# A change to a kernel

A Trainium2 kernel in raw Bass. Each change is traced through the code before it is run; then its result is given, and at the end why.

## The inputs

From the reference program:

~~~python
D_MODEL = 1024
BATCH = 1
SEQ = 512
DEPTH = 4
DEC_BATCH = 1
DEC_SEQ = 32
PAST_LEN = 256
CHUNK = 64
EPS = 1e-6
NEG_INF = -1e30
MIXER_PATTERN = ('gla', 'band_attn', 'rglru')
GLA_HEADS = 4
GLA_DK = D_MODEL // 2 // GLA_HEADS
GLA_DV = D_MODEL // GLA_HEADS
GLA_GATE_RANK = 16
GLA_GATE_TAU = 16.0
GLA_IN = 2 * GLA_HEADS * GLA_DK + 2 * GLA_HEADS * GLA_DV
ATT_HEADS = 16
ATT_DH = D_MODEL // ATT_HEADS
ATT_PREV_CHUNKS = 8
ATT_BAND = ATT_PREV_CHUNKS * CHUNK
ATT_MAX_REL = 128
LRU_WIDTH = ((4 * D_MODEL // 3 + 255) // 256) * 256
LRU_BLOCKS = 16
LRU_BLOCK = LRU_WIDTH // LRU_BLOCKS
CONV_WIDTH = 4
LRU_C = 8.0
D_FF = ((8 * D_MODEL // 3 + 255) // 256) * 256
kernel_name = 'hybrid_streaming_encoder_step'
~~~

The reference program's inputs, by name, type and shape:

~~~text
x_prompt: float32 [1, 512, 1024]
x_sample: float32 [1, 32, 1024]
state_l0_gla: float32 [1, 4, 128, 256]
cache_l1_k: float32 [1, 256, 16, 64]
cache_l1_v: float32 [1, 256, 16, 64]
state_l2_h: float32 [1, 1536]
state_l2_conv: float32 [1, 3, 1536]
state_l3_gla: float32 [1, 4, 128, 256]
l0_norm_mix: float32 [1024]
l0_gla_w_in: float32 [1024, 3072]
l0_gla_w_gate_a: float32 [1024, 16]
l0_gla_w_gate_b: float32 [16, 512]
l0_gla_b_gate: float32 [512]
l0_gla_head_norm: float32 [256]
l0_gla_w_out: float32 [1024, 1024]
l0_norm_ffn: float32 [1024]
l0_ffn_w_in: float32 [1024, 5632]
l0_ffn_w_out: float32 [2816, 1024]
l1_norm_mix: float32 [1024]
l1_att_w_qkv: float32 [1024, 3072]
l1_att_rel_bias: float32 [16, 257]
l1_att_w_out: float32 [1024, 1024]
l1_norm_ffn: float32 [1024]
l1_ffn_w_in: float32 [1024, 5632]
l1_ffn_w_out: float32 [2816, 1024]
l2_norm_mix: float32 [1024]
l2_lru_w_in: float32 [1024, 3072]
l2_lru_conv_w: float32 [4, 1536]
l2_lru_conv_b: float32 [1536]
l2_lru_w_rgate: float32 [16, 96, 96]
l2_lru_b_rgate: float32 [1536]
l2_lru_w_igate: float32 [16, 96, 96]
l2_lru_b_igate: float32 [1536]
l2_lru_lambda: float32 [1536]
l2_lru_w_out: float32 [1536, 1024]
l2_norm_ffn: float32 [1024]
l2_ffn_w_in: float32 [1024, 5632]
l2_ffn_w_out: float32 [2816, 1024]
l3_norm_mix: float32 [1024]
l3_gla_w_in: float32 [1024, 3072]
l3_gla_w_gate_a: float32 [1024, 16]
l3_gla_w_gate_b: float32 [16, 512]
l3_gla_b_gate: float32 [512]
l3_gla_head_norm: float32 [256]
l3_gla_w_out: float32 [1024, 1024]
l3_norm_ffn: float32 [1024]
l3_ffn_w_in: float32 [1024, 5632]
l3_ffn_w_out: float32 [2816, 1024]
final_norm: float32 [1024]
~~~

## The kernel

This version passes the check below. Parts that the changes do not touch are left out, as marked.

~~~python
from contextlib import ExitStack
import concourse.bass as bass
from concourse import mybir
F32 = mybir.dt.float32
F32R = mybir.dt.float32r
U32 = mybir.dt.uint32
ALU = mybir.AluOpType
ACT = mybir.ActivationFunctionType
AX = mybir.AxisListType
ds = bass.ds
P = 128
D_MODEL, SEQ, DEC_SEQ, PAST = 1024, 512, 32, 256
TOK = SEQ + DEC_SEQ
HALF = TOK // 2
XT = D_MODEL // P
EPS = 1e-6
NEG_INF = -1e30
GLA_HEADS, GLA_DK, GLA_DV, GATE_RANK, GATE_TAU = 4, 128, 256, 16, 16.0
CHUNK = 64
NCHUNK = SEQ // CHUNK
QT = SEQ // P
VT = GLA_DV // P
ATT_HEADS, ATT_DH, MAX_REL = 16, 64, 128
PAIRS = ATT_HEADS // 2
REL = 2 * MAX_REL + 1
BT_ROW = SEQ + P
CT = PAST // P
# ... lines 28 to 33 stand in the diff
GT = 3
NGROUP = LT // GT
CPAD = CONV_W - 1
GATE_TILES = [[(0, 0), (1, 0)], [(0, 1), (1, 1), (2, 1)], [(1, 2), (2, 2)]]
GATE_LIST = [t for row in GATE_TILES for t in row]
D_FF = 2816
FT = D_FF // P
# ... lines 41 to 56 left out
COL_B, ROWS_B = columns(VEC_B)
COL_C, ROWS_C = columns(VEC_C)
MIXERS = ["gla", "att", "lru", "gla"]
MIX_BLOCKS = {"gla": 1 + 6 * GLA_HEADS, "att": 3 * PAIRS, "lru": 2 * LT}
MIX_OUT_K = {"gla": XT, "att": XT, "lru": LT}
def schedule(layers):
    at, base = 0, {}
    for i in range(layers):
        for name, n in (("mix_in", MIX_BLOCKS[MIXERS[i]]), ("mix_out", XT),
                        ("up0", 2 * FH), ("down0", XT), ("up1", 2 * FH), ("down1", XT)):
            base[i, name] = at
            at += n
    return base, at
def encoder_step(nc, d, o, layers=4):
    base, total_blocks = schedule(layers)
    stat_of, n_stat = {}, 0
    for i in range(layers):
        stat_of[i, "mix"] = n_stat
        n_stat += 1
        stat_of[i, "ffn"] = n_stat
        n_stat += 1
    stat_of["final"] = n_stat
    gla_no = {0: 0, 3: 1}
    last = layers - 1
    ctx = ExitStack()
    with ctx:
        def sb(name, shape, dt=F32, c=ctx):
            return c.enter_context(nc.sbuf_tensor(name, shape, dt))
        def sem(name):
            return ctx.enter_context(nc.semaphore(name))
        x = sb("x", [P, XT, TOK])
        xg_hi = sb("xg_hi", [P, XT, TOK], F32R)
        xg_lo = sb("xg_lo", [P, XT, TOK], F32R)
        raw = [sb(f"raw{s}", [P, KMAX, P]) for s in range(2)]
        w_hi = [sb(f"w_hi{s}", [P, KMAX, P], F32R) for s in range(2)]
        w_lo = [sb(f"w_lo{s}", [P, KMAX, P], F32R) for s in range(2)]
        ident = sb("ident", [P, P])
        mean_x = sb("mean_x", [P, 1])
        mean_h = sb("mean_h", [P, P])
        eps = sb("eps", [P, 1])
        vec_a = sb("vec_a", [P, ROWS_A])
# ... lines 98 to 104 stand in the diff
        chunk_go = sb("chunk_go", [P, TOK])
        tri = sb("tri", [P, P], U32)
        s_in = sb("s_in", [P, GLA_DV])
        lam_t = [sb(f"lam{n}", [P, LT]) for n in range(6)]
        lru_c8 = sb("lru_c8", [P, LT])
        def with_region(make):
            with ExitStack() as c:
                return make(lambda name, shape, dt=F32: sb(name, shape, dt, c))
# ... lines 113 to 119 left out
        def make_gla(a):
# ... lines 121 to 127 left out
            b.update(low=a("gla_low", [GATE_RANK, TOK]), wb=a("gla_wb", [GATE_RANK, GLA_HEADS * GLA_DK]),
# ... lines 129 to 132 left out
            with ExitStack() as c:
                b["on"] = sb("gla_on", [P, XT, TOK], F32, c)
            b["y_lo"] = a("gla_y_lo", [P, XT, TOK], F32R)
            return b
        def make_att(a):
            b = {n: [a(f"att_{n}{c}", [P, TOK]) for c in range(2)] for n in ("q", "k", "v")}
            b.update(y_hi=a("att_y_hi", [P, XT, TOK], F32R), y_lo=a("att_y_lo", [P, XT, TOK], F32R),
# ... lines 140 to 142 left out
                     bias=[a(f"att_bias{c}", [P, 2, SEQ]) for c in range(2)],
# ... lines 144 to 161 left out
        A0, A1, A2, A3 = (ctx.enter_context(nc.psum_tensor(f"aux{i}", [P, 512], F32)) for i in range(4))
        def halves(ap):
            return ap.rearrange("p (a n) -> p a n", a=2)
        def one(t, m, cols=slice(0, TOK), rows=slice(0, P)):
            return t[rows, ds(m, 1), cols].rearrange("p a n -> p (a n)")
        bias_dram = nc.dram_tensor("bias_scratch", (ATT_HEADS, BT_ROW), F32).ap()
        s_x, s_vec, s_rel, s_bs = sem("x_rows_in"), sem("vec_rows_in"), sem("rel_in"), sem("bias_stored")
        s_cd, s_cp, s_row = sem("const_vector"), sem("const_pool"), sem("bias_rows")
        s_vt, s_vc = sem("vectors_turned"), sem("vectors_ready")
# ... lines 171 to 177 stand in the diff
            "gate_b_in", "gate_mm", "z", "abs", "exp", "ln", "min", "g", "cumsum", "exps", "diff", "exp_kd"))
        s_qe, s_ke, s_kd, s_vtm, s_vte, s_kdm, s_kde, s_atm, s_ate, s_um, s_s, s_om, s_oe, s_sil = (sem("gla_" + n) for n in (
            "qe", "ke", "kd", "v_turned", "v_rows", "kd_turned", "kd_rows", "scores", "masked", "outer", "state",
            "o_mm", "o_read", "silu"))
        s_asm = sem("gla_sample_scores")
        s_at0, s_sin, s_sout, s_hst, s_hrt, s_hn, s_on, s_yv, s_yhi, s_ylo = (sem("gla_" + n) for n in (
            "at_zero", "state_in", "state_out", "head_mean", "head_rms", "head_inv", "o_normed", "y", "y_hi", "y_lo"))
        s_bt = [sem(f"att_bias_in{c}") for c in range(2)]
        s_kc = [sem(f"att_cache_in{c}") for c in range(2)]
        s_btm, s_tm, s_te, s_kvo, s_sm, s_sc, s_p, s_iv, s_pn, s_ptm, s_pte, s_pvm, s_ahi, s_alo = (
            sem("att_" + n) for n in ("bias_masked", "turned", "turned_read", "kv_out", "score_mm",
                                      "score", "prob", "inv_sum", "prob_normed", "prob_turned", "prob_read",
                                      "pv_mm", "y_hi", "y_lo"))
        s_pad, s_gw0, s_gin, s_gelu, s_cst, s_c0, s_tap, s_gsm, s_gmm, s_gsg, s_ta, s_a2, s_w, s_sqr, s_ix, s_u, s_scan = (
            sem("lru_" + n) for n in ("pad", "gate_zero", "gate_in", "gelu", "conv_state", "conv0", "taps", "gate_sample",
                                      "gate_mm", "sigmoid", "tanh_exp", "a2", "w", "sqrt", "ix", "u", "scan"))
        s_lyv, s_lyhi, s_lylo, s_tlm, s_tlr, s_tlo, s_le, s_l = (sem("lru_" + n) for n in (
            "y", "y_hi", "y_lo", "tail_turned", "tail_rows", "tail_out", "lam_exp", "lam"))
        s_yc, s_ym, s_ye0, s_ye1, s_yo, s_lab = (sem(n) for n in ("y_cols", "y_turned", "y_rows_lo", "y_rows_hi", "y_out", "lam_abs"))
        s_go, s_lst, s_p0, s_tri, s_hp = (sem(n) for n in ("go_ones", "lam_steps", "pool_consts", "tri", "head_square"))
        def one3(t, n, a, b, parts=slice(0, P)):
            return t[parts, ds(n, 1), a:b].rearrange("p a n -> p (a n)")
        ORDER = ["mix_in", "mix_out", "up0", "down0", "up1", "down1"]
        END_BANKS = ((A0, A1), (slot[0][:, 0, :], slot[0][:, 1, :]))
        SCORE_BANK = (A0, A1)
        def item(t):
            return (ALL, (t + 1) * P) if t < QT else (SAMPLE, PAST + DEC_SEQ)
        def heads_at(n):
            return [(h, n - GLA_STEPS * h) for h in range(GLA_HEADS) if 0 <= n - GLA_STEPS * h < 3 * GLA_STEPS]
        def due(n, first, every):
            return (n - first) // every if n >= first and (n - first) % every == 0 and (n - first) // every < ITEMS else None
        GATE_RING = (A0, A1, A3)
        OUTER_RING = (A0, A2, A1, A3)
        GLA_STEPS = 4 * XT
        GLA_BLOCKS = 6 * GLA_HEADS + 1
        R0 = 4 * GLA_HEADS + 1
        def w3(name):
            return d[name].rearrange("(k p) n -> p k n", p=P)
        def gain(name, m):
            return vec_a[:, ds(m + COL_A[name], 1)]
        def norm_after(i, what):
# ... lines 219 to 224 stand in the diff
                return {"mix_out": MIX_OUT_K[MIXERS[i]], "up0": XT, "down0": FH, "up1": XT, "down1": FH}[ORDER[n]]
            if i == last:
                return None
            return "low" if MIXERS[i + 1] == "gla" else XT
        def split_tiles(i, name):
            return XT * (1 + 2 * i + (name == "down1"))
        block = ctx.enter_context(nc.Block())
        @block.sync
        def _(sp):
# ... lines 234 to 236 left out
            def load(b, par, src, kt):
                if not (isinstance(b, int) and b < 2):
                    sp.wait_ge(s_lo, b - 1)
                sp.dma_start(raw[par][:, 0:kt, :], src).then_inc(s_raw[par], 16)
            def load_gates(g):
                if not (isinstance(g, int) and g == 0):
# ... lines 243 to 255 left out
            for i in range(layers):
                pre, kind = f"l{i}_", MIXERS[i]
                b0 = base[i, "mix_in"]
                if kind == "gla":
                    gl = gla_no[i]
                    w, p0 = w3(pre + "gla_w_in"), b0 % 2
                    if b0:
                        sp.wait_ge(s_lo, b0 - 1)
                    sp.dma_start(raw[p0][:, 0, :].rearrange("p (k n) -> p k n", k=XT),
                                 w3(pre + "gla_w_gate_a")).then_inc(s_raw[p0], 16)
# ... lines 266 to 269 left out
                    def store_states(h):
                        sp.wait_ge(s_s, (h + (4 * gl + 1)) * (NCHUNK + 1))
                        for n, src in zip((2, 3) if gl == 0 else (12, 13), (GL["s"][:, NCHUNK - 1, :], GL["s_out"][:, :])):
                            sp.dma_start(o[n][0, h, :, :], src).then_inc(s_sout, 16)
# ... lines 274 to 287 left out
                elif kind == "att":
                    w = w3(pre + "att_w_qkv")
                    wo_att = w3(pre + "att_w_out")
                    def load_pair(j):
# ... lines 292 to 294 left out
                        sp.dma_start(AT["bias"][j % 2][:, :, :], src).then_inc(s_bt[j % 2], 16)
# ... lines 296 to 298 left out
                    def store_kv(j):
                        sp.wait_ge(s_te, 3 * j + 3)
                        for n, src in ((4, AT["k_t"]), (5, AT["v_t"])):
                            dst = o[n].rearrange("a (t p) h e -> (a p) t (h e)", p=P)
                            sp.dma_start(dst[:, :, j * P:(j + 1) * P], src[:, 0:QT, :]).then_inc(s_kvo, 16)
                            dst = o[n + 2].rearrange("a t h e -> (a t) (h e)")
                            sp.dma_start(dst[:, j * P:(j + 1) * P], src[0:DEC_SEQ, QT, :]).then_inc(s_kvo, 16)
# ... lines 306 to 337 left out
                b0, kt = base[i, "mix_out"], MIX_OUT_K[kind]
# ... lines 339 to 342 left out
                if kind == "lru":
                    sp.wait_ge(s_tlr, GT)
                    for n, rows in ((9, slice(0, 3)), (11, slice(3, 6)), (8, slice(6, 7)), (10, slice(7, 8))):
                        dst = o[n][0] if rows.stop <= 6 else o[n]
                        sp.dma_start(dst, LR["tail_rows"][rows, :]).then_inc(s_tlo, 16)
                wi, wo = w3(pre + "ffn_w_in"), w3(pre + "ffn_w_out")
                for hf in range(2):
# ... lines 350 to 354 left out
                    with sp.Fori(0, XT // 2) as m2:
                        for j in range(2):
                            load(b0 + m2 * 2 + j, (b0 + j) % 2,
                                 wo[:, hf * FH:(hf + 1) * FH, ds(m2 * (2 * P) + j * P, P)], FH)
# ... lines 359 to 367 left out
        def _(act):
# ... lines 369 to 375 left out
            def split(b, par, kt):
                if kt is None:
                    return
                act.wait_ge(s_raw[par], (b - par) * 8 + 16)
                if not (isinstance(b, int) and b < 2):
                    act.wait_ge(s_mm, b - 1)
                if kt == "low":
                    src = raw[par][:, 0, :].rearrange("p (k n) -> p k n", k=XT)
                    dst = w_hi[par][:, 0:XT, :].rearrange("p k (c n) -> p k c n", n=GATE_RANK)
                    for c in range(P // GATE_RANK):
                        ins = act.activation(dst[:, :, c, :], src, ACT.Copy)
                    ins.then_inc(s_hi, 1)
                else:
# ... lines 389 to 404 stand in the diff
            act.wait_ge(s_lab, 1)
            act.activation(lam_t[0][:, :], lam_t[0][:, :], ACT.Exp, scale=-1.0).then_inc(s_le, 1)
            def gla(i, b0):
                gl = gla_no[i]
                def gate(h):
                    q = h + 4 * gl
                    act.wait_ge(s_z, q + 1)
# ... lines 412 to 416 left out
                    act.activation(GL["ez"][:, :], GL["ez"][:, :], ACT.Ln, bias=1.0).then_inc(s_ln, 1)
# ... lines 418 to 447 left out
                def o_read(h, j):
# ... lines 449 to 452 left out
                    if j == 0:
                        for n in range(VT):
                            cols = slice(n * DEC_SEQ, (n + 1) * DEC_SEQ)
# ... lines 456 to 458 left out
                    act.activation(sq[:, 0:SEQ], bank[:, :], ACT.Square).then_inc(s_oe, 1)
                def head_rms(h):
# ... lines 461 to 464 left out
                    act.activation(GL["inv"][:, SEQ:TOK], A1[:, 0:DEC_SEQ], ACT.Sqrt, bias=eps[:, 0:1]).then_inc(s_hrt, 1)
                def silu(m):
                    act.wait_ge(s_free, b0 + R0 + m + 1)
# ... lines 468 to 499 left out
            def attention(i, b0):
# ... lines 501 to 509 left out
                def rows_out(j, n):
                    act.wait_ge(s_tm, 3 * j + n + 1)
                    if n == 0 and j:
                        act.wait_ge(s_kvo, 64 * j)
# ... lines 514 to 522 left out
                def cols(j, e, t):
# ... lines 524 to 569 left out
            def lru(i, b0):
                def group(g, first, nxt):
                    b, par = g * 6 + b0, b0 % 2
                    for j in range(GT):
# ... lines 574 to 576 left out
                        act.wait_ge(s_free, b + j + 1)
                        act.activation(LR["gate"][:, j, :], LR["gate"][:, j, :], ACT.Gelu_apprx_tanh).then_inc(s_gelu, 1)
                    for j in range(GT):
                        split(b + GT + j + 1, (par + GT + j + 1) % 2, XT if j < GT - 1 else nxt)
                        act.wait_ge(s_free, b + (GT + j + 1))
# ... lines 582 to 584 left out
                        act.activation(LR["xc"][:, j, 0:SEQ], LR["xp"][:, j, 0:SEQ], ACT.Identity, scale=cw, bias=cb)
                        act.activation(LR["xc"][:, j, SEQ:TOK], LR["xp"][:, j, SEQ + CPAD:TOK + CPAD], ACT.Identity,
                                       scale=cw, bias=cb).then_inc(s_c0, 1)
                    act.wait_ge(s_gsm, g + 1)
                    for n in range(2 * GT):
                        t, dst = n // 2, (LR["r"], LR["i"])[n % 2]
                        name = ("l2_lru_b_rgate", "l2_lru_b_igate")[n % 2]
                        bias = vec_b[:, ds(g * GT + (COL_B[name] + t), 1)]
                        act.wait_ge(s_gmm, g * 6 + (n + 1))
                        act.activation(dst[:, t, SEQ:TOK], A2[:, n * DEC_SEQ:(n + 1) * DEC_SEQ], ACT.Sigmoid, bias=bias)
                        act.activation(dst[:, t, 0:SEQ], GATE_RING[n % 3][:, :], ACT.Sigmoid, bias=bias).then_inc(s_gsg, 1)
# ... lines 596 to 600 left out
                    for t in range(GT):
                        act.wait_ge(s_w, g * GT + (t + 1))
                        act.activation(LR["t"][:, t, :], LR["r"][:, t, :], ACT.Sqrt, scale=-1.0).then_inc(s_sqr, 1)
                    for t in range(GT):
                        act.wait_ge(s_lyv, g * GT + (t + 1))
                        act.activation(one(LR["y_hi"], g * GT + t), LR["gate"][:, t, :], ACT.Copy).then_inc(s_lyhi, 1)
                act.wait_ge(s_l, 1)
                group(0, True, XT)
                with act.Fori(1, NGROUP - 1) as g:
                    group(g, False, XT)
                group(NGROUP - 1, False, LT)
                for n, bank in enumerate(GATE_RING):
                    act.wait_ge(s_tlm, n + 1)
                    act.activation(LR["tail_rows"][:, n * 512:(n + 1) * 512], bank[0:8, :], ACT.Copy).then_inc(s_tlr, 1)
            def project_out(i, name, b0, kt):
                p0 = b0 % 2
                norm = None if name == "down0" else norm_after(i, name)
                def two(m2, nxt, ahead=False):
# ... lines 619 to 631 stand in the diff
                {"gla": gla, "att": attention, "lru": lru}[MIXERS[i]](i, base[i, "mix_in"])
                project_out(i, "mix_out", base[i, "mix_out"], MIX_OUT_K[MIXERS[i]])
                for hf in range(2):
                    b0, q0 = base[i, f"up{hf}"], (2 * i + hf) * FH
                    def up(t, first, nxt):
                        split(b0 + t * 2 + 1, 1 - b0 % 2, XT)
                        if first and hf == 0:
                            stat(stat_of[i, "ffn"])
                        act.wait_ge(s_free, b0 + t * 2 + 1)
# ... lines 641 to 643 left out
                        act.activation(one(FF["h_hi"], t), FF["u"][:, :], ACT.Copy).then_inc(s_hhi, 1)
                    up(0, True, XT)
                    with act.Fori(1, FH - 1) as t:
                        up(t, False, XT)
                    up(FH - 1, False, FH)
                    project_out(i, f"down{hf}", base[i, f"down{hf}"], FH)
            stat(stat_of["final"])
# ... lines 651 to 655 left out
        def _(dve):
            dve.memset(mean_x[:, :], 1.0 / D_MODEL)
# ... lines 658 to 661 left out
            dve.memset(eps[:, :], EPS).then_inc(s_cd, 1)
# ... lines 663 to 666 left out
            def split(b, par, kt):
                if kt is None:
                    return
                dve.wait_ge(s_hi, b + 1)
                if kt == "low":
                    src = raw[par][:, 0, :].rearrange("p (k n) -> p k n", k=XT)
                    hi = w_hi[par][:, 0:XT, :].bitcast(F32).rearrange("p k (c n) -> p k c n", n=GATE_RANK)
                    dst = w_lo[par][:, 0:XT, :].rearrange("p k (c n) -> p k c n", n=GATE_RANK)
                    for c in range(P // GATE_RANK):
                        ins = dve.tensor_tensor(dst[:, :, c, :], src, hi[:, :, c, :], ALU.subtract)
                    ins.then_inc(s_lo, 1)
# ... lines 678 to 683 stand in the diff
                                         ALU.mult, ALU.subtract).then_inc(s_xlo, 1)
            def read(b, par, dst, rows=P):
                dve.wait_ge(s_mm, b + 1)
                dve.tensor_tensor(halves(dst), slot[par][0:rows, :, 0:HALF], halves(rstd[0:rows, :]),
# ... lines 688 to 695 stand in the diff
                dve.wait_ge(s_rstd, k + 1)
            split(0, 0, "low")
            for m in range(XT):
                dve.wait_ge(s_xt, m + 1)
# ... lines 700 to 705 stand in the diff
            def step(ins):
                nonlocal done
                done += 1
                ins.then_inc(s_lst, 1)
                dve.wait_ge(s_lst, done)
            dve.wait_ge(s_le, 1)
            step(dve.tensor_scalar(tmp[:, :], e[:, :], 2.0, None, ALU.add))
            step(dve.reciprocal(poly[:, :], tmp[:, :]))
            step(dve.tensor_tensor(z[:, :], e[:, :], poly[:, :], ALU.mult))
            step(dve.tensor_tensor(z2[:, :], z[:, :], z[:, :], ALU.mult))
            step(dve.tensor_scalar(poly[:, :], z2[:, :], 1.0 / 17, 1.0 / 15, ALU.mult, ALU.add))
            for n in (13, 11, 9, 7, 5, 3, 1):
                step(dve.tensor_tensor(tmp[:, :], poly[:, :], z2[:, :], ALU.mult))
                step(dve.tensor_scalar(poly[:, :], tmp[:, :], 1.0 / n, None, ALU.add))
            step(dve.scalar_tensor_tensor(tmp[:, :], poly[:, :], -2.0 * LRU_C, z[:, :], ALU.mult, ALU.mult))
            step(dve.tensor_scalar(low[:, :], lam, 0.0, LRU_C, ALU.min, ALU.mult))
            dve.tensor_tensor(lru_c8[:, :], low[:, :], tmp[:, :], ALU.add).then_inc(s_l, 1)
            def gla(i, b0):
                gl = gla_no[i]
                bg, hn = COL_A[f"l{i}_gla_b_gate"], COL_A[f"l{i}_gla_head_norm"]
                def take(n):
                    b = b0 + n
                    if n < R0:
# ... lines 729 to 732 left out
                        elif j == 1:
                            dve.wait_ge(s_kd, q)
                        elif q:
# ... lines 736 to 740 left out
                def gate_in(h):
                    q = h + 4 * gl
                    bias = vec_a[:, bg + h:bg + h + 1]
# ... lines 744 to 746 left out
                    dve.tensor_scalar(GL["z"][:, HALF:TOK], A3[:, 0:HALF], bias, None, ALU.add).then_inc(s_z, 1)
                    dve.wait_ge(s_z, q + 1)
                    dve.tensor_scalar(GL["mn"][:, :], GL["z"][:, :], 0.0, None, ALU.min).then_inc(s_mn, 1)
                def cumsum(h):
# ... lines 751 to 757 left out
                    dve.tensor_tensor_scan(GL["b"][:, :], chunk_go[:, :], GL["mn"][:, :], 0.0, ALU.mult, ALU.add).then_inc(s_b, 1)
# ... lines 759 to 764 left out
                def q_decayed(h):
                    q = h + 4 * gl
                    dve.wait_ge(s_e, q + 1)
                    dve.wait_ge(s_free, b0 + 4 * h + 2)
                    if h >= 2:
                        dve.wait_ge(s_om, 2 * (q - 1))
                    dve.scalar_tensor_tensor(GL["qe"][h % 2][:, :], GL["q"][:, :], GLA_DK ** -0.5, GL["eb"][:, :],
                                             ALU.mult, ALU.mult).then_inc(s_qe, 1)
                def mask(h):
# ... lines 774 to 778 left out
                    dve.copy_predicated(GL["at"][:, :, :], tri[:, :].unsqueeze(1).broadcast_to([P, QT, P]),
                                        A2[:, :].rearrange("p (t n) -> p t n", n=P)).then_inc(s_ate, 1)
                def mask_sample(h):
                    dve.wait_ge(s_asm, h + 4 * gl + 1)
                    dve.copy_predicated(GL["at_s"][:, :], tri[0:DEC_SEQ, 0:DEC_SEQ], A2[0:DEC_SEQ, 0:DEC_SEQ]).then_inc(s_ate, 1)
                def state(h, c):
# ... lines 785 to 788 left out
                    if c == 0:
                        dve.wait_ge(s_om, 2 * q)
                        dve.wait_ge(s_sout, q * 32)
                        dve.tensor_copy(GL["s"][:, 0, :], u).then_inc(s_s, 1)
                    elif c < NCHUNK:
                        dve.wait_ge(s_s, n)
                        dve.scalar_tensor_tensor(GL["s"][:, c, :], GL["s"][:, c - 1, :], dec[:, c:c + 1], u,
                                                 ALU.mult, ALU.add).then_inc(s_s, 1)
                    else:
                        dve.wait_ge(s_sin, q * 16 + 16)
                        dve.scalar_tensor_tensor(GL["s_out"][:, :], s_in[:, :], dec[:, c:c + 1], u,
                                                 ALU.mult, ALU.add).then_inc(s_s, 1)
                def head_inv(h):
                    q = h + 4 * gl
                    dve.wait_ge(s_hrt, q + 1)
                    dve.reciprocal(GL["inv"][:, :], GL["inv"][:, :]).then_inc(s_hn, 1)
                def o_norm(h, j):
                    dve.wait_ge(s_hn, h + 4 * gl + 1)
                    dve.scalar_tensor_tensor(GL["on"][:, 2 * h + j, :], GL["o"][:, j, :], vec_a[:, hn + j:hn + j + 1],
                                             GL["inv"][:, :], ALU.mult, ALU.mult).then_inc(s_on, 1)
                def gated(m):
                    dve.wait_ge(s_sil, gl * XT + m + 1)
                    dve.wait_ge(s_on, gl * XT + m + 1)
                    dve.tensor_tensor(GL["yv"][:, :], GL["on"][:, m, :], GL["r"][:, m % 2, :], ALU.mult).then_inc(s_yv, 1)
# ... lines 813 to 858 left out
            def attention(i, b0):
                def take(n):
# ... lines 861 to 867 left out
                    else:
                        dve.wait_ge(s_mm, b + 1)
                        dve.scalar_tensor_tensor(halves(dst[:, ::-1]), slot[b % 2][:, :, 0:HALF], -ATT_DH ** -0.5,
                                                 halves(rstd[:, :]), ALU.mult, ALU.mult).then_inc(s_free, 1)
# ... lines 872 to 884 left out
                def inverse(j, t):
                    z, (rows, w), r = j * ITEMS + t, item(t), 2 * (t % 2)
                    dve.wait_ge(s_p, 2 * z + 2)
                    dve.reciprocal(AT["inv"][rows, r:r + 2], AT["tot"][rows, r:r + 2]).then_inc(s_iv, 1)
                    dve.wait_ge(s_iv, z + 1)
                    for e in range(2):
                        dve.tensor_scalar(AT["p"][r + e][rows, 0:w], AT["p"][r + e][rows, 0:w],
                                          AT["inv"][rows, r + e:r + e + 1], None, ALU.mult).then_inc(s_pn, 1)
# ... lines 893 to 927 left out
            def lru(i, b0):
                conv_state = vec_c[:, :].rearrange("p (r c) -> p r c", c=LT)
                def group(g, first, nxt):
                    b, par = g * 6 + b0, b0 % 2
# ... lines 932 to 938 left out
                    for j in range(GT):
# ... lines 940 to 947 left out
                        dve.tensor_tensor(LR["xp"][:, j, 2 * CPAD + SEQ:], ps[:, 1, cut:HALF], rstd[:, SEQ:TOK],
                                          ALU.mult).then_inc(s_free, 1)
# ... lines 950 to 959 left out
                    for t in range(GT):
                        dve.wait_ge(s_gsg, g * 6 + (2 * t + 2))
                        dve.tensor_tensor(LR["i"][:, t, :], LR["i"][:, t, :], LR["xc"][:, t, :], ALU.mult).then_inc(s_ix, 1)
                    for t in range(GT):
                        dve.wait_ge(s_ta, g * GT + (t + 1))
                        dve.tensor_tensor(LR["r"][:, t, :], LR["a"][:, t, :], LR["a"][:, t, :], ALU.mult).then_inc(s_a2, 1)
                        dve.wait_ge(s_a2, g * GT + (t + 1))
                        dve.scalar_tensor_tensor(LR["r"][:, t, :], LR["r"][:, t, :], 1.0, LR["t"][:, t, :],
                                                 ALU.add, ALU.mult).then_inc(s_w, 1)
                    for t in range(GT):
# ... lines 970 to 972 left out
                        dve.tensor_tensor(LR["i"][:, t, :], LR["i"][:, t, :], LR["t"][:, t, :], ALU.mult).then_inc(s_u, 1)
                        dve.wait_ge(s_u, n + 1)
                        dve.tensor_tensor_scan(LR["xc"][:, t, 0:SEQ], LR["a"][:, t, 0:SEQ], LR["i"][:, t, 0:SEQ], 0.0,
                                               ALU.mult, ALU.add)
                        dve.tensor_tensor_scan(LR["xc"][:, t, SEQ:TOK], LR["a"][:, t, SEQ:TOK], LR["i"][:, t, SEQ:TOK],
                                               vec_b[:, ds(n + COL_B["state_l2_h"], 1)], ALU.mult, ALU.add).then_inc(s_scan, 1)
# ... lines 979 to 982 left out
                        dve.tensor_tensor(LR["gate"][:, t, :], LR["xc"][:, t, :], LR["gate"][:, t, :], ALU.mult).then_inc(s_lyv, 1)
                        dve.wait_ge(s_lyv, n + 1)
                        dve.wait_ge(s_lyhi, n + 1)
                        dve.tensor_tensor(one(LR["y_lo"], n), LR["gate"][:, t, :], one(LR["y_hi"], n).bitcast(F32),
                                          ALU.subtract).then_inc(s_lylo, 1)
                group(0, True, XT)
                with dve.Fori(1, NGROUP - 1) as g:
                    group(g, False, XT)
                group(NGROUP - 1, False, LT)
            def project_out(i, name, b0, kt):
                p0 = b0 % 2
                norm = None if name == "down0" else norm_after(i, name)
                def two(m2, nxt, ahead=False):
                    for j in range(2):
                        m, b = m2 * 2 + j, b0 + m2 * 2 + j
                        if j or not ahead:
                            split(b + 1, (p0 + j + 1) % 2, nxt if j else kt)
# ... lines 1000 to 1005 stand in the diff
                if ahead:
                    two(0, kt, True)
                with dve.Fori(1 if ahead else 0, XT // 2 - 1) as m2:
                    two(m2, kt)
                two(XT // 2 - 1, next_k(i, name))
            for i in range(layers):
                {"gla": gla, "att": attention, "lru": lru}[MIXERS[i]](i, base[i, "mix_in"])
                project_out(i, "mix_out", base[i, "mix_out"], MIX_OUT_K[MIXERS[i]])
                for hf in range(2):
                    b0, q0 = base[i, f"up{hf}"], (2 * i + hf) * FH
                    def up(t, first, nxt):
                        b, p0 = b0 + t * 2, b0 % 2
                        split(b + 1, 1 - p0, XT)
                        if first and hf == 0:
                            stat(stat_of[i, "ffn"], rstd)
                        read(b, p0, FF["g"][:, :])
                        split(b + 2, p0, nxt)
                        read(b + 1, 1 - p0, FF["u"][:, :])
                        dve.wait_ge(s_free, b + 2)
                        dve.wait_ge(s_sg, t + (q0 + 1))
                        dve.tensor_tensor(FF["u"][:, :], FF["sg"][:, :], FF["u"][:, :], ALU.mult).then_inc(s_h, 1)
                        dve.wait_ge(s_hhi, t + (q0 + 1))
                        dve.tensor_tensor(one(FF["h_lo"], t), FF["u"][:, :], one(FF["h_hi"], t).bitcast(F32),
                                          ALU.subtract).then_inc(s_hlo, 1)
                    up(0, True, XT)
                    with dve.Fori(1, FH - 1) as t:
                        up(t, False, XT)
                    up(FH - 1, False, FH)
                    project_out(i, f"down{hf}", base[i, f"down{hf}"], FH)
            stat(stat_of["final"], rstd)
            for m in range(XT):
                dve.scalar_tensor_tensor(EN["y"][:, m, :], x[:, m, :], gain("final_norm", m), rstd[:, :],
                                         ALU.mult, ALU.mult).then_inc(s_yc, 1)
# ... lines 1039 to 1043 left out
        def _(pe):
            def turn(out, in_, at=0):
                rows = slice(at, at + in_.shape[0])
                return pe.transpose(out, in_, ident[rows, rows])
# ... lines 1048 to 1053 left out
            for m in range(XT):
                if m >= 2:
                    pe.wait_ge(s_x0, m - 1)
# ... lines 1057 to 1059 left out
            pe.wait_ge(s_x0, XT)
            def k_step(par, k, kt, hi, lo):
                for w, a, at in ((w_hi, hi, 0), (w_hi, lo, 1), (w_lo, hi, 2)):
                    for hf in range(2):
                        ins = pe.matmul(slot[par][:, hf, 0:HALF], w[par][:, k, :], a[:, k, hf * HALF:(hf + 1) * HALF],
                                        start=(k == 0 and at == 0), stop=(k == kt - 1 and at == 2))
                return ins
            def mm_block(b, par, kt, hi, lo, ready=None, hooks={}, between=None):
                pe.wait_ge(s_lo, b + 1)
                if not (isinstance(b, int) and b < 2):
                    pe.wait_ge(s_free, b - 1)
                for k in range(kt):
                    if k in hooks:
                        hooks[k]()
                    if ready:
                        pe.wait_ge(ready[0], ready[1](k))
                    ins = k_step(par, k, kt, hi, lo)
                    if k == kt - 1:
                        ins.then_inc(s_mm, 1)
                    if between:
# ... lines 1080 to 1100 stand in the diff
                    q = h + 4 * gl
                    if h == 0:
                        pe.wait_ge(s_wb, 16 * (gl + 1))
                        pe.wait_ge(s_free, b0 + 1)
                        pe.wait_ge(s_rstd, stat_of[i, "mix"] + 1)
                    else:
                        pe.wait_ge(s_ate, 2 * q)
                        pe.wait_ge(s_vte, 2 * q)
                    wb = GL["wb"][:, h * P:(h + 1) * P]
                    pe.matmul(A2[:, 0:HALF], wb, GL["low"][:, 0:HALF], start=True, stop=True)
# ... lines 1111 to 1118 left out
                def scores(h):
# ... lines 1120 to 1123 left out
                    for t in range(QT):
                        cols = slice(t * P, (t + 1) * P)
                        ins = pe.matmul(A2[:, cols], GL["ke"][:, cols], GL["qe"][h % 2][:, cols], start=True, stop=True)
                    ins.then_inc(s_atm, 1)
                def scores_sample(h):
                    pe.wait_ge(s_ate, 2 * (h + 4 * gl) + 1)
                    pe.matmul(A2[0:DEC_SEQ, 0:DEC_SEQ], GL["ke"][:, SEQ:TOK], GL["qe"][h % 2][:, SEQ:TOK],
                              start=True, stop=True).then_inc(s_asm, 1)
                def turn_v(h, j):
                    q = h + 4 * gl
                    pe.wait_ge(s_free, b0 + 4 * h + 4 + j)
# ... lines 1135 to 1155 left out
                def out(h, j, t):
                    q, bank, vj = h + 4 * gl, (A0, A1)[j], slice(j * P, (j + 1) * P)
                    qe = GL["qe"][h % 2]
                    if j == 0 and t == 0:
                        pe.wait_ge(s_s, (q + 1) * (NCHUNK + 1))
                        for n in range(VT):
                            cols, vn = slice(n * DEC_SEQ, (n + 1) * DEC_SEQ), slice(n * P, (n + 1) * P)
# ... lines 1163 to 1165 left out
                    for c in (2 * t, 2 * t + 1):
                        if c:
                            cols = slice(c * CHUNK, (c + 1) * CHUNK)
# ... lines 1169 to 1204 left out
            def attention(i, b0):
                def scores(j, t):
                    z, (q, k) = j * ITEMS + t, (AT["q"][j % 2], AT["k"][j % 2])
                    if t == 0:
                        pe.wait_ge(s_free, b0 + 3 * j + 3)
# ... lines 1210 to 1293 left out
                for m in range(2):
                    pe.wait_ge(s_lo, b + m + 1)
                    pe.wait_ge(s_free, b + m - 1)
# ... lines 1297 to 1309 left out
            def lru(i, b0):
                def group(g, first):
                    b, par = g * 6 + b0, b0 % 2
# ... lines 1313 to 1318 left out
                    if first:
                        pe.wait_ge(s_rstd, stat_of[i, "mix"] + 1)
# ... lines 1321 to 1329 left out
                    for n in range(2 * GT):
                        if n >= 3:
                            pe.wait_ge(s_gsg, g * 6 + (n - 2))
                        gate(GATE_RING[n % 3][:, :], n % 2, n // 2, slice(0, SEQ)).then_inc(s_gmm, 1)
# ... lines 1334 to 1343 left out
            def project_out(b0, kt, hi, lo, ready):
                p0 = b0 % 2
# ... lines 1346 to 1351 left out
            for i in range(layers):
                hi, lo, ready = {"gla": gla, "att": attention, "lru": lru}[MIXERS[i]](i, base[i, "mix_in"])
# ... lines 1354 to 1363 left out
            stat_sum(stat_of["final"], mean_x)
            stat_spread(stat_of["final"])
            pe.wait_ge(s_yc, XT)
            pe.wait_ge(s_free, total_blocks)
            for t in range(QT + 1):
                rows, cols = (P, slice(t * P, (t + 1) * P)) if t < QT else (DEC_SEQ, slice(SEQ, TOK))
# ... lines 1370 to 1372 left out
                for half in range(2):
                    for c in range(4):
                        ins = turn(END_BANKS[t % 2][half][0:rows, c * P:(c + 1) * P], EN["y"][:, 4 * half + c, cols])
                    ins.then_inc(s_ym, 1)
        @block.gpsimd
        def _(pool):
            pool.memset(ident[:, :], 0.0).then_inc(s_p0, 1)
# ... lines 1380 to 1382 left out
            pool.affine_select(ident[:, :], ident[:, :], pattern=[[-1, P]], compare_op=ALU.not_equal, fill=1.0, base=0,
                               channel_multiplier=1).then_inc(s_cp, 1)
            pool.affine_select(ST["tri_f"][:, :], ST["tri_f"][:, :], pattern=[[1, P]], compare_op=ALU.is_ge, fill=0.0, base=0,
# ... lines 1386 to 1389 left out
            pool.tensor_copy(tri[:, :], ST["tri_f"][:, :]).then_inc(s_tri, 1)
            flat = SEQ - 1 - MAX_REL
            pool.dma_start(ST["rel_rev"][:, :], d["rel_rev"][:, 0:REL - 1]).then_inc(s_rel, 16)
            pool.wait_ge(s_rel, 16)
            pool.tensor_scalar(ST["bias_rows"][:, 0:flat], ST["bias_rows"][:, 0:flat], ST["rel_rev"][:, 0:1], None, ALU.mult)
            pool.tensor_scalar(ST["bias_rows"][:, flat:flat + REL - 1], ST["rel_rev"][:, :], -1.0, None,
                               ALU.mult).then_inc(s_row, 1)
# ... lines 1397 to 1422 stand in the diff
                pool.dma_start(GL["wb"][:, :], d[f"l{i}_gla_w_gate_b"]).then_inc(s_wb, 16)
                def keys(h):
                    q = h + 4 * gl
                    pool.wait_ge(s_free, b0 + 4 * h + 3)
                    pool.wait_ge(s_e, q + 1)
                    pool.wait_ge(s_atm, q)
                    pool.wait_ge(s_asm, q)
                    pool.tensor_tensor(GL["ke"][:, :], GL["k"][:, :], GL["enb"][:, :], ALU.mult).then_inc(s_ke, 1)
                    pool.wait_ge(s_ekd, q + 1)
                    pool.wait_ge(s_vtm, 2 * q)
                    pool.tensor_tensor(GL["kd"][:, :], GL["k"][:, :], GL["ekd"][:, :], ALU.mult).then_inc(s_kd, 1)
                def squares(h):
                    q = h + 4 * gl
                    pool.wait_ge(s_oe, 2 * q + 2)
                    pool.tensor_tensor(GL["sq0"][:, :], GL["sq0"][:, :], GL["sq1"][:, :], ALU.add).then_inc(s_hp, 1)
                for h in range(GLA_HEADS):
                    keys(h)
                    if h:
                        squares(h - 1)
                squares(GLA_HEADS - 1)
                pool.wait_ge(s_wb, 16 * (gl + 1))
                pool.wait_ge(s_sout, 32 * GLA_HEADS * (gl + 1))
            def attention(i, b0):
                pool.wait_ge(s_sq, stat_of[i, "mix"] + 1)
                for j in range(PAIRS):
                    pool.wait_ge(s_bt[j % 2], (j // 2 + 1) * 16)
                    pool.memset(AT["bias"][j % 2][CHUNK:P, :, SEQ - CHUNK:SEQ], -NEG_INF).then_inc(s_btm, 1)
                pool.wait_ge(s_kvo, 64 * PAIRS)
            def lru(i, b0):
# ... lines 1452 to 1463 stand in the diff
def kernel(**inputs):
    import numpy as _np
    import concourse.bacc as _bacc
    from concourse import mybir as _mybir
    from concourse.bass_utils import run_bass_kernel_spmd as _run
    nc = _bacc.Bacc("TRN2", target_bir_lowering=False, num_devices=1)
# ... lines 1470 to 1481 left out
~~~

## The check

Each version is built for the chip and then run in the instruction-level simulator with its race detector on. The run must end, and the outputs must be finite and agree with the reference within bounds. A version can fail by a data race, a semaphore race, a deadlock, NaN or inf, wrong values, a read of memory that it has not written, or a refusal by the build. The simulator fills memory that was never written with NaN and refuses most reads of bytes that still belong to an earlier tile.

## Change 1, to the kernel above

~~~diff
--- before.py
+++ after.py
@@ -28,6 +28,7 @@
 ITEMS = QT + 1
 ALL, SAMPLE = slice(0, P), slice(P - DEC_SEQ, P)
 PAIR_STEPS = 3 * XT
+SUM_AT, SPREAD_AT = 6, 2
 AHEAD = XT - 1
 LRU_W, LRU_BLK, CONV_W, LRU_C = 1536, 96, 4, 8.0
 LT = LRU_W // P
@@ -98,7 +99,7 @@
         vec_b = sb("vec_b", [P, ROWS_B])
         vec_c = sb("vec_c", [P, ROWS_C])
         sq_sum = sb("sq_sum", [P, TOK])
-        sq_one = sb("sq_one", [P, TOK])
+        sq_x = [sb(f"sq_x{c}", [P, TOK]) for c in range(2)]
         rms5 = sb("rms5", [P, QT + 1])
         inv5 = sb("inv5", [P, QT + 1])
         rstd = sb("rstd", [P, TOK])
@@ -171,7 +172,7 @@
         s_raw = [sem(f"raw_in{s}") for s in range(2)]
         s_hi, s_lo, s_mm, s_free = sem("w_hi"), sem("w_lo"), sem("block_done"), sem("block_read")
         s_xt, s_x0, s_xhi, s_xlo = sem("x_turned"), sem("x_start"), sem("xg_hi"), sem("xg_lo")
-        s_p1, s_p2, s_sq = sem("square"), sem("square_added"), sem("squares_summed")
+        s_xsq, s_xad, s_sq = sem("x_square"), sem("square_added"), sem("squares_summed")
         s_st1, s_rms, s_inv, s_st2, s_rstd = (sem(n) for n in ("mean_mm", "rms", "inv_rms", "inv_spread", "inv_ready"))
         s_sg, s_h, s_hhi, s_hlo = sem("ffn_silu"), sem("ffn_h"), sem("h_hi"), sem("h_lo")
         s_wb, s_gm, s_z, s_abs, s_exp, s_ln, s_mn, s_g, s_b, s_e, s_df, s_ekd = (sem("gla_" + n) for n in (
@@ -219,6 +220,10 @@
             if what == "mix_out":
                 return f"l{i}_norm_ffn"
             return f"l{i + 1}_norm_mix" if i < last else "final_norm"
+        def norm_no(i, name):
+            if name == "mix_out":
+                return stat_of[i, "ffn"]
+            return stat_of[i + 1, "mix"] if i < last else stat_of["final"]
         def next_k(i, name):
             n = ORDER.index(name) + 1
             if n < len(ORDER):
@@ -389,16 +394,27 @@
                     act.activation(w_hi[par][:, 0:kt, :], raw[par][:, 0:kt, :], ACT.Copy).then_inc(s_hi, 1)
             def xg_split(m, norm):
                 act.activation(one(xg_hi, m), one(x, m), ACT.Copy, scale=gain(norm, m)).then_inc(s_xhi, 1)
+            def x_square(k, m, par, first=False):
+                if first:
+                    if k:
+                        act.wait_ge(s_st1, k)
+                    act.activation(sq_sum[:, :], one(x, m), ACT.Square).then_inc(s_xsq, 1)
+                    return
+                if k:
+                    act.wait_ge(s_sq, k)
+                    act.wait_ge(s_xad, m + ((XT - 2) * k - 2))
+                elif m > 2:
+                    act.wait_ge(s_xad, m - 2)
+                act.activation(sq_x[par][:, :], one(x, m), ACT.Square).then_inc(s_xsq, 1)
             def stat(k):
                 act.wait_ge(s_st1, k + 1)
-                act.activation(rms5[:, 0:QT], A2[:, 480:480 + QT], ACT.Sqrt, bias=eps[:, 0:1])
-                act.activation(rms5[0:DEC_SEQ, QT:QT + 1], A2[0:DEC_SEQ, 480 + QT:481 + QT], ACT.Sqrt,
-                               bias=eps[0:DEC_SEQ, 0:1]).then_inc(s_rms, 1)
+                act.activation(rms5[:, :], A2[:, 480:481 + QT], ACT.Sqrt, bias=eps[:, 0:1]).then_inc(s_rms, 1)
             act.wait_ge(s_vc, 3)
             act.wait_ge(s_cd, 1)
             split(0, 0, "low")
             for m in range(XT):
                 act.wait_ge(s_x0, m + 1)
+                x_square(0, m, m % 2, first=(m == 0))
                 xg_split(m, "l0_norm_mix")
             lam = vec_b[:, COL_B["l2_lru_lambda"]:COL_B["l2_lru_lambda"] + LT]
             act.activation(lam_t[0][:, :], lam, ACT.Abs).then_inc(s_lab, 1)
@@ -619,13 +635,14 @@
                     for j in range(2):
                         if j or not ahead:
                             split(b0 + m2 * 2 + (j + 1), (p0 + j + 1) % 2, nxt if j else kt)
+                        if norm:
+                            act.wait_ge(s_free, b0 + m2 * 2 + (j + 1))
+                            x_square(norm_no(i, name), m2 * 2 + j, j, first=(isinstance(m2, int) and m2 + j == 0))
                         if norm and norm != "final_norm":
-                            act.wait_ge(s_free, b0 + m2 * 2 + (j + 1))
                             xg_split(m2 * 2 + j, norm)
                 ahead = name == "mix_out" and MIXERS[i] == "att"
-                if ahead:
-                    two(0, kt, True)
-                with act.Fori(1 if ahead else 0, XT // 2 - 1) as m2:
+                two(0, kt, ahead)
+                with act.Fori(1, XT // 2 - 1) as m2:
                     two(m2, kt)
                 two(XT // 2 - 1, next_k(i, name))
             for i in range(layers):
@@ -678,6 +695,10 @@
                 else:
                     dve.tensor_tensor(w_lo[par][:, 0:kt, :], raw[par][:, 0:kt, :], w_hi[par][:, 0:kt, :].bitcast(F32),
                                       ALU.subtract).then_inc(s_lo, 1)
+            def last_square(k):
+                dve.wait_ge(s_xsq, XT * (k + 1))
+                dve.wait_ge(s_xad, (XT - 2) * (k + 1))
+                dve.tensor_tensor(sq_sum[:, :], sq_sum[:, :], sq_x[(XT - 1) % 2][:, :], ALU.add).then_inc(s_sq, 1)
             def xg_split(m, norm, u):
                 dve.wait_ge(s_xhi, u + 1)
                 dve.scalar_tensor_tensor(one(xg_lo, m), one(x, m), gain(norm, m), one(xg_hi, m).bitcast(F32),
@@ -688,8 +709,7 @@
                                   ALU.mult).then_inc(s_free, 1)
             def stat(k, dst):
                 dve.wait_ge(s_rms, k + 1)
-                dve.reciprocal(inv5[:, 0:QT], rms5[:, 0:QT])
-                dve.reciprocal(inv5[0:DEC_SEQ, QT:QT + 1], rms5[0:DEC_SEQ, QT:QT + 1]).then_inc(s_inv, 1)
+                dve.reciprocal(inv5[:, :], rms5[:, :]).then_inc(s_inv, 1)
                 dve.wait_ge(s_st2, k + 1)
                 dve.tensor_copy(dst[:, 0:SEQ], A3[:, :])
                 dve.tensor_copy(dst[:, SEQ:TOK], A2[:, 0:DEC_SEQ]).then_inc(s_rstd, 1)
@@ -700,6 +720,7 @@
                 dve.tensor_copy(x[:, m, 0:SEQ], slot[m % 2][:, 0, :])
                 dve.tensor_copy(x[:, m, SEQ:TOK], slot[m % 2][:, 1, 0:DEC_SEQ]).then_inc(s_x0, 1)
                 xg_split(m, "l0_norm_mix", m)
+            last_square(0)
             e, z, z2, poly, tmp, low = lam_t
             lam = vec_b[:, COL_B["l2_lru_lambda"]:COL_B["l2_lru_lambda"] + LT]
             done = 0
@@ -1000,6 +1021,8 @@
                         dve.wait_ge(s_mm, b + 1)
                         dve.tensor_tensor(halves(one(x, m)), slot[(p0 + j) % 2][:, :, 0:HALF], halves(one(x, m)),
                                           ALU.add).then_inc(s_free, 1)
+                        if norm and isinstance(m, int) and m == XT - 1:
+                            last_square(norm_no(i, name))
                         if norm and norm != "final_norm":
                             xg_split(m, norm, m + split_tiles(i, name))
                 ahead = name == "mix_out" and MIXERS[i] == "att"
@@ -1080,21 +1103,20 @@
                         between(k)
             def stat_sum(k, mean):
                 pe.wait_ge(s_sq, k + 1)
-                for t in range(QT):
-                    pe.matmul(A2[:, 480 + t:481 + t], sq_sum[:, t * P:(t + 1) * P], mean[:, 0:1], start=True, stop=True)
-                pe.matmul(A2[0:DEC_SEQ, 480 + QT:481 + QT], sq_sum[:, SEQ:TOK], mean[:, 0:1], start=True,
-                          stop=True).then_inc(s_st1, 1)
+                for t in range(QT + 1):
+                    cols = slice(t * P, (t + 1) * P) if t < QT else slice(TOK - P, TOK)
+                    ins = pe.matmul(A2[:, 480 + t:481 + t], sq_sum[:, cols], mean[:, 0:1], start=True, stop=True)
+                ins.then_inc(s_st1, 1)
             def stat_spread(k):
                 pe.wait_ge(s_inv, k + 1)
                 for t in range(QT):
                     pe.matmul(A3[:, t * P:(t + 1) * P], inv5[:, t:t + 1].broadcast_to([P, P]), ident[:, :], start=True, stop=True)
-                pe.matmul(A2[:, 0:DEC_SEQ], inv5[0:DEC_SEQ, QT:QT + 1].broadcast_to([DEC_SEQ, P]),
-                          ident[0:DEC_SEQ, 0:DEC_SEQ], start=True, stop=True).then_inc(s_st2, 1)
+                pe.matmul(A2[:, 0:DEC_SEQ], inv5[SAMPLE, QT:QT + 1].broadcast_to([DEC_SEQ, P]),
+                          ident[SAMPLE, SAMPLE], start=True, stop=True).then_inc(s_st2, 1)
             def first_two(i, b0, k, seen, extra=None):
                 p0 = b0 % 2
-                mm_block(b0, p0, XT, xg_hi, xg_lo, ready=(s_xlo, lambda n: seen + n + 1))
-                stat_sum(k, mean_x)
-                mm_block(b0 + 1, 1 - p0, XT, xg_hi, xg_lo, hooks={4: lambda: stat_spread(k)})
+                mm_block(b0, p0, XT, xg_hi, xg_lo, ready=(s_xlo, lambda n: seen + n + 1), hooks={SUM_AT: lambda: stat_sum(k, mean_x)})
+                mm_block(b0 + 1, 1 - p0, XT, xg_hi, xg_lo, hooks={SPREAD_AT: lambda: stat_spread(k)})
             def gla(i, b0):
                 gl = gla_no[i]
                 def gate(h):
@@ -1397,26 +1419,15 @@
             pool.wait_ge(s_row, 1)
             pool.dma_start(bias_dram, ST["bias_rows"][:, :]).then_inc(s_bs, 16)
             pool.wait_ge(s_bs, 16)
-            def x_square(m, n1, n2, stat, first=False, final=False):
-                if first:
-                    if not (isinstance(stat, int) and stat == 0):
-                        pool.wait_ge(s_st1, stat)
-                    pool.tensor_tensor(sq_sum[:, :], one(x, m), one(x, m), ALU.mult).then_inc(s_p2, 1)
-                    return
-                pool.wait_ge(s_p2, n2)
-                pool.tensor_tensor(sq_one[:, :], one(x, m), one(x, m), ALU.mult).then_inc(s_p1, 1)
-                pool.wait_ge(s_p1, n1 + 1)
-                pool.tensor_tensor(sq_sum[:, :], sq_sum[:, :], sq_one[:, :], ALU.add).then_inc(s_sq if final else s_p2, 1)
-            def x_norm_sum(n, stat, ready, b):
-                n1, n2 = n * (XT - 1), n * (XT - 1)
-                pool.wait_ge(ready, b + 1)
-                x_square(0, n1, n2, stat, first=True)
-                with pool.Fori(1, XT - 1) as m:
-                    pool.wait_ge(ready, m + (b + 1))
-                    x_square(m, m + (n1 - 1), m + n2, stat)
-                pool.wait_ge(ready, b + XT)
-                x_square(XT - 1, n1 + XT - 2, n2 + XT - 1, stat, final=True)
-            x_norm_sum(0, 0, s_x0, 0)
+            def x_norm_sum(k):
+                def add(m, par):
+                    pool.wait_ge(s_xsq, m + (XT * k + 1))
+                    if m > 1:
+                        pool.wait_ge(s_xad, m + ((XT - 2) * k - 1))
+                    pool.tensor_tensor(sq_sum[:, :], sq_sum[:, :], sq_x[par][:, :], ALU.add).then_inc(s_xad, 1)
+                for m in range(1, XT - 1):
+                    add(m, m % 2)
+            x_norm_sum(0)
             def gla(i, b0):
                 gl = gla_no[i]
                 pool.wait_ge(s_mm, b0 + 1)
@@ -1452,12 +1463,10 @@
                 pool.wait_ge(s_mm, b0 + 1)
                 pool.memset(LR["gate_w"][:, :, :, :], 0.0).then_inc(s_gw0, 1)
                 pool.wait_ge(s_tlo, 64)
-            n_sum = 1
             for i in range(layers):
                 {"gla": gla, "att": attention, "lru": lru}[MIXERS[i]](i, base[i, "mix_in"])
-                x_norm_sum(n_sum, stat_of[i, "ffn"], s_free, base[i, "mix_out"])
-                x_norm_sum(n_sum + 1, stat_of[i + 1, "mix"] if i < last else stat_of["final"], s_free, base[i, "down1"])
-                n_sum += 2
+                x_norm_sum(norm_no(i, "mix_out"))
+                x_norm_sum(norm_no(i, "down1"))
 _OUTS = [(1, SEQ, D_MODEL), (1, DEC_SEQ, D_MODEL), (1, 4, 128, 256), (1, 4, 128, 256),
          (1, SEQ, ATT_HEADS, ATT_DH), (1, SEQ, ATT_HEADS, ATT_DH), (1, DEC_SEQ, ATT_HEADS, ATT_DH), (1, DEC_SEQ, ATT_HEADS, ATT_DH),
          (1, LRU_W), (1, CPAD, LRU_W), (1, LRU_W), (1, CPAD, LRU_W), (1, 4, 128, 256), (1, 4, 128, 256)]
~~~

### Trace

1. Hunks in order.
 - SUM_AT=6 and SPREAD_AT=2 are added.
 - `sq_one` becomes `sq_x[0..1]`, which adds 544*4 = 2176 bytes per partition.
 - `s_p1, s_p2` become `s_xsq, s_xad`.
 - `norm_no` is added.
 - ACT gains `x_square`, its `stat` reads five columns at once, and the calls enter the start loop and `project_out`, whose first `two` is peeled.
 - DVE gains `last_square`, and its `stat` takes one reciprocal over `inv5`.
 - PE's `stat_sum` uses columns 416..543 for the last tile. `stat_spread` reads `SAMPLE`, and both run as hooks.
 - Pool drops its squares and keeps six adds per norm.

2. Names and counts. `s_xsq` gains 8 per norm: m=0 into `sq_sum`, m=1..7 into `sq_x[m%2]`. `s_xad` gains 6 per norm (m=1..6 on Pool). `s_sq` gains 1, from `last_square`. The `norm_no` values are 1, 2, 3, ... in order for (0, mix_out), (0, down1), (1, mix_out) and so on. `down0` never calls it, since a test of `norm` guards every use in `project_out`, and Pool names only mix_out and down1.

3. Is a slot of `sq_x` overwritten before it is read? For k=0, m=1 and 2 write fresh slots, and m=3 waits `s_xad` >= 1, which is the add of m=1. For k=5, m=1 uses slot 1, last read by `last_square(4)`; `act.wait_ge(s_sq, k)` waits 5. m=2 waits 2+30-2 = 30, the sixth add of k=4. m=3 waits 31, the first add of k=5. m=7 waits 35, the add of m=5. Reuse is covered.

4. Is `sq_sum` ordered? The m=0 square waits `s_st1` >= k, so `stat_sum(k-1)` has finished reading. Pool add(1) waits `s_xsq` >= 8k+2, which covers both squares. Add(2) waits 8k+3 and `s_xad` >= 6k+1; add(6) waits 8k+7 and 6k+5. `last_square` waits 8(k+1) and 6(k+1). PE waits `s_sq` >= k+1. Every link is a completion wait, and one engine alone increments each semaphore.

5. Does ACT read x too early? In `project_out`, `act.wait_ge(s_free, b0 + m2 * 2 + (j + 1))` now stands ahead of the square, also for `final_norm`. At the start, `s_x0` is waited. The next write of x[m] by DVE, in a later projection, lies behind `s_rstd` of this norm, hence behind its squares. `first` needs an int m2, and ACT now calls `two(0, kt, ahead)` with Fori(1, 3), so blocks 0,1 / 2..5 / 6,7 are each done once. DVE keeps its own loop start, and its last call has int m=7, so `last_square` fires once.

6. Is the sample statistic placed right? The stationary operand is `sq_sum` columns 416..543, so tokens 512..543 land on partitions 96..127 of column 484. `SAMPLE` is slice(96,128). `inv5[SAMPLE, 4]` against `ident[SAMPLE, SAMPLE]` starts both operands at partition 96, a legal row group, with K=32. The column's other partitions hold finite means of tokens 416..511 and are not used. ACT now reads [128,5], all written by five full-height matmuls.

7. Do the hooks stall PE? `stat_sum` at k=6 of block b0 waits `s_sq`. In a projection DVE issues `last_square` before `xg_split(7)`, at the start after it, and neither waits for this PE block. The spread at k=2 waits `s_inv`; ACT and DVE reach `stat` after splitting block b0+1, and that split is what lets PE begin the block. Slot accumulation lies in other banks than A2 and A3, so the inserted matmuls clear nothing there. No stall follows.

8. ACT now waits for Pool inside a projection. Formerly Pool's sums fed only `stat`, after the projection. What must Pool have passed beforehand? In GLA it passes `pool.wait_ge(s_sout, 128)`. Those stores come from `store_states`, defined in SP's gla branch ahead of the mix_out part, so they appear issued by then. In attention it is `s_kvo` >= 512, with `store_kv` likewise in the branch. The call lines are left out, but nothing printed puts them late.

9. LRU layer: Pool ends `lru` with `pool.wait_ge(s_tlo, 64)`. The four stores raising `s_tlo` stand in SP after `b0, kt = base[i, "mix_out"], MIX_OUT_K[kind]` and four left-out lines. The names b0 and kt are set there for the mix_out loads, and the visible down loop has the same four-line form: a Fori, a for, and a two-line load. SP therefore very likely issues all eight loads before `sp.wait_ge(s_tlr, GT)`. The left-out lines themselves are not visible.

10. Running i=2, mix_out, k = norm_no(2, "mix_out") = 5, with b0 the base:
 - ACT m=0: split b0+1, square. m=1: split b0+2, wait `s_xad` >= 29. m=2: split b0+3, wait 30. Norms 0..4 gave 30, so all pass.
 - ACT m=3: split b0+4, then wait `s_xad` >= 31. That is Pool's add(1) of k=5.
 - Pool stands at `s_tlo` >= 64, ahead of `x_norm_sum(norm_no(i, "mix_out"))`.
 - SP: load(b0+6) waits `s_lo` >= b0+5, the split of b0+4, which is met. load(b0+7) waits `s_lo` >= b0+6, the split of b0+5.
 - DVE's split(b0+5) waits `s_hi` >= b0+6, incremented by ACT's split(b0+5). That is the first act of m=4, behind the blocked m=3.

11. Can anything break the ring? `s_tlr` is met, since ACT's tail copies come before its `project_out`, so only SP's position holds the stores. Pool's queue is in order, so the add cannot pass the `s_tlo` wait. ACT's split(b0+5) cannot pass its own wait. In the old code ACT's only waits here were `s_free`, `s_raw` and `s_mm`, so it ran on, SP finished loading, and Pool caught up before `stat`. The ring ACT → Pool → SP → DVE → ACT is new and does not depend on timing.

12. Down1 in the same layer: Pool goes from one sum to the next with nothing between, so no such ring forms there. The growth of 2176 bytes cannot be set against a total; the other tensors are not all printed.

13. Weighing: the counts, buffer reuse and sample rows hold. The one fault is the ring in layer 2's output projection, certain on every schedule if the four unseen lines are the loads, as their place and names indicate. The forecast is a deadlock at ACT's square of tile 3, with `s_xad` at 30 and 31 awaited.

Verdict before the run: it deadlocks (chance of passing: 12 in 100).

### Result

The version deadlocked.

~~~text
DeadlockException: Deadlock detected!
simulate(): machine quiescent with 5 timeline(s) still parked — deadlock:
  Core 0: PL waits for SP, SP waits for DVE, DVE waits for ACT, ACT waits for PL.
  The program has branches, so an instruction said to be still to come may never run.
  Core 0: PL is stuck at I-18612 (EventSemaphore, just before kernel.py:1427): lru_tail_out (Sem208) is 0 and must be >= 64. SP I-678 (DMACopy, kernel.py:352) would add 16, but comes 4 instructions after I-18786, where SP is stuck; 3 more instructions would add to it.
  Core 0: SP is stuck at I-18786 (FusedRegOps, just before kernel.py:245): w_lo (Sem112) is 214 and must be >= 215. DVE I-6484 (TensorTensor, kernel.py:696) adds 1 on each pass of its loop, and DVE is stuck in that loop at I-18965; 71 more instructions would add to it.
  Core 0: DVE is stuck at I-18965 (FusedRegOps, just before kernel.py:704): xg_hi (Sem117) is 43 and must be >= 44. ACT I-3086 (Activation, kernel.py:396) adds 1 on each pass of its loop, and ACT is stuck in that loop at I-18863; 15 more instructions would add to it.
  Core 0: ACT is stuck at I-18863 (FusedRegOps, just before kernel.py:408): square_added (Sem120) is 30 and must be >= 31. PL I-18613 (TensorTensor, kernel.py:1427) would add 1, but comes 1 instruction after I-18612, where PL is stuck; 23 more instructions would add to it.
  ... the rest is left out
~~~

## Trying a fix

Steps 10 and 11 found it: Pool at lru_tail_out 0 of 64, SP at w_lo 214 of 215, DVE at xg_hi 43 of 44, ACT at square_added 30 of 31. Pool should issue the tail stores itself, keeping `s_tlo` ahead of the sums that gate the FFN's writes.

~~~diff
--- before.py
+++ after.py
@@ -346,9 +346,4 @@
                         for j in range(2):
                             load(b0 + m2 * 2 + j, (b0 + j) % 2, w[:, :, ds(m2 * (2 * P) + j * P, P)], kt)
-                if kind == "lru":
-                    sp.wait_ge(s_tlr, GT)
-                    for n, rows in ((9, slice(0, 3)), (11, slice(3, 6)), (8, slice(6, 7)), (10, slice(7, 8))):
-                        dst = o[n][0] if rows.stop <= 6 else o[n]
-                        sp.dma_start(dst, LR["tail_rows"][rows, :]).then_inc(s_tlo, 16)
                 wi, wo = w3(pre + "ffn_w_in"), w3(pre + "ffn_w_out")
                 for hf in range(2):
@@ -1463,4 +1458,8 @@
                 pool.wait_ge(s_mm, b0 + 1)
                 pool.memset(LR["gate_w"][:, :, :, :], 0.0).then_inc(s_gw0, 1)
+                pool.wait_ge(s_tlr, GT)
+                for n, rows in ((9, slice(0, 3)), (11, slice(3, 6)), (8, slice(6, 7)), (10, slice(7, 8))):
+                    dst = o[n][0] if rows.stop <= 6 else o[n]
+                    pool.dma_start(dst, LR["tail_rows"][rows, :]).then_inc(s_tlo, 16)
                 pool.wait_ge(s_tlo, 64)
             for i in range(layers):
~~~

ACT raises `s_tlr` to 3 before `project_out`, so Pool can issue all four stores, see 64 and start its adds without SP. Waiting on SP before its loads would instead block ACT's last LRU split. Counts and memory stay the same, and the FFN still writes behind `s_tlo`. The risk is a fault in layer 2's FFN or layer 3, which the run never reached; layers 0 and 1 passing the same code makes that modest. Chance of passing: 87 in 100.

The patched version passed the check.

The run confirms that layer 2's ring is gone and that layer 3 and the final norm also pass; no chip was run. The patch cures the fault: the tail stores no longer stand behind SP's loads of the output projection. In the try, "without SP" holds for issuing the stores only: ACT's tail copies, and the squares that Pool adds, still need weights that SP loads. Pool's first add in this projection, and so ACT's square of tile 3, still waits for all four tail stores to land.

## Why change 1 failed

The rule is that an in-order queue offers no result from behind a blocked wait, so a wait must not need anything that follows, in a ring of queues, from that result. It comes from the code: `pool.wait_ge(s_tlo, 64)` stands ahead of the adds. The old Pool sums fed only `stat`, after the projection. A chip would hang too: the Trainium skill's page "Debugging Trainium Hangs" names unsatisfiable semaphore waits as a cause.

The trace in hindsight. The verdict was right; steps 10 and 11 decided it. Step 10's "DVE's split(b0+5) waits `s_hi` >= b0+6" reads the code rightly, but DVE does not get that far: it is parked earlier, in `xg_split` for m=3, on ACT's `s_xhi`. The ring still runs DVE to ACT.

Step 9 rested on left-out lines; the message settles it, since SP is stuck ahead of the tail store. Its guess at their form was off: the patch's context shows the load there on one line, not two. Step 8's count of 128 is that of layer 0 only, since layer 3 waits for 256. The step guessed at unseen store calls; the failing run got past layers 0 and 1, and the patched version also ran layer 3. The space doubt of step 12 is settled by the build.

To carry over. When an engine's results become needed inside a phase instead of after it, list every wait standing before them in its queue, and check that none needs anything that itself needs those results, such as a store queued behind loads which that phase must feed.
